# A change to a kernel

A Trainium2 kernel in Tile for eight cores. Each change is traced through the code before it is run; then its result is given, and at the end why.

## The inputs

From the reference program:

~~~python
D_MODEL = 1024
BATCH = 1
SEQ = 512
DEPTH = 2
CTX_LEN = 256
GRID_W = 64
N_HEADS = 16
N_KV_HEADS = 4
HEAD_DIM = 64
GROUP = N_HEADS // N_KV_HEADS
WINDOW = 128
BLOCK = 128
ROPE_BASE = 10000.0
ROPE_AXIS_DIM = HEAD_DIM // 2
GLA_HEADS = 4
GLA_DK = (D_MODEL // 2) // GLA_HEADS
GLA_DV = D_MODEL // GLA_HEADS
GLA_RANK = 16
GLA_NORMALIZER = 16.0
GLA_CHUNK = 64
D_FF = 4 * D_MODEL
N_MOD = 6
EPS = 1e-6
ATT_Q = N_HEADS * HEAD_DIM
ATT_KV = N_KV_HEADS * HEAD_DIM
GLA_K = GLA_HEADS * GLA_DK
GLA_V = GLA_HEADS * GLA_DV
IN_SIZES = (ATT_Q, ATT_KV, ATT_KV, GLA_K, GLA_K, GLA_V, GLA_V, 2 * GLA_RANK, D_MODEL, D_MODEL)
D_IN = ATT_Q + 2 * ATT_KV + 2 * GLA_K + 2 * GLA_V + 2 * GLA_RANK + 2 * D_MODEL
kernel_name = "hybrid_gqa_gla_prefix_dit"
NEG = -1e30
_drawn_inputs = setup_float32
def setup_float32(seed: int = 0) -> dict:
    key = jax.random.key(0)
    ks = jax.random.split(key, 20)
    nrm = lambda k, shape, s: jax.random.normal(k, shape, dtype=jnp.float32) * s
    D = D_MODEL
    return {
        "x": nrm(ks[0], (BATCH, SEQ, D), 1.0),
        "c": nrm(ks[1], (BATCH, D), 1.0),
        "ctx": nrm(ks[2], (BATCH, CTX_LEN, D), 1.0),
        "c_ctx": nrm(ks[3], (D,), 1.0),
        "w_mod": nrm(ks[4], (DEPTH, D, N_MOD * D), 0.5 * D ** -0.5),
        "b_mod": nrm(ks[5], (DEPTH, N_MOD * D), 0.02),
        "g_norm1": 1.0 + nrm(ks[6], (DEPTH, D), 0.1),
        "w_in": nrm(ks[7], (DEPTH, D, D_IN), D ** -0.5),
        "q_gain": 1.0 + nrm(ks[8], (DEPTH, HEAD_DIM), 0.1),
        "k_gain": 1.0 + nrm(ks[9], (DEPTH, HEAD_DIM), 0.1),
        "sink": nrm(ks[10], (DEPTH, N_HEADS), 0.5),
        "w_decay": nrm(ks[11], (DEPTH, 2, GLA_RANK, GLA_K), GLA_RANK ** -0.5),
        "b_decay": nrm(ks[12], (DEPTH, 2, GLA_K), 0.5),
        "gla_gain": 1.0 + nrm(ks[13], (DEPTH, GLA_DV), 0.1),
        "w_branch_attn": nrm(ks[14], (DEPTH, ATT_Q, D), ATT_Q ** -0.5),
        "w_branch_gla": nrm(ks[15], (DEPTH, GLA_V, D), GLA_V ** -0.5),
        "w_out": nrm(ks[16], (DEPTH, D, D), D ** -0.5),
        "g_norm2": 1.0 + nrm(ks[17], (DEPTH, D), 0.1),
        "w_ff1": nrm(ks[18], (DEPTH, D, D_FF), D ** -0.5),
        "w_ff2": nrm(ks[19], (DEPTH, D_FF, D), D_FF ** -0.5),
    }
def setup_float32(seed=0):
    import zlib
    import numpy as np
    out = dict(_drawn_inputs(seed))
    spreads = {}
    factors = {'q_gain': 8.0, 'k_gain': 8.0, 'sink': 8.0, 'gla_gain': 3.615}
    for name, (base, spread) in spreads.items():
        noise = np.random.default_rng([zlib.crc32(name.encode()), seed]).standard_normal(out[name].shape)
        drawn = base * np.exp(spread * noise) if base else spread * noise
        out[name] = jnp.asarray(drawn.astype(out[name].dtype))
    for name, factor in factors.items():
        out[name] = (out[name] * factor).astype(out[name].dtype)
    return out
def setup_inputs():
    return {k: jnp.asarray(v).astype(jnp.bfloat16) for k, v in setup_float32(0).items()}
~~~

## The kernel

This version passes the check below. Parts that the changes do not touch are left out, as marked.

~~~python
import ml_dtypes
import numpy as np
import concourse.bass as bass
from concourse import mybir
from concourse.kernels.custom_comms.mesh import tile_mesh_allgather_device, tile_mesh_alltoall_device
BF = mybir.dt.bfloat16
F16 = mybir.dt.float16
F32 = mybir.dt.float32
AF = mybir.ActivationFunctionType
ALU = mybir.AluOpType
AX = mybir.AxisListType
GROUPS = [list(range(8))]
EPS = 1e-6
ALL8 = ("core_a", "core_b", "hbm")
def input_shard_spec():
    return {
        "x": (None, None, ALL8),
        "ctx": (None, None, ALL8),
        "g_norm1": (None, ALL8),
        "g_norm2": (None, ALL8),
        "gla_gain": (None, "hbm"),
        "sink": (None, ALL8),
# ... lines 23 to 54 left out
class Stream:
    def __init__(self, name, T, v):
        self.name, self.T, self.v = name, T, v
        self.nt, self.nch = T // 128, T // 64
        self.subs = [self]
    def sub(self, t):
        n = self.nt // len(self.subs)
        return self.subs[t // n], t % n
def kernel(tc, ins, outs):
    from contextlib import ExitStack
    with ExitStack() as es:
        build(tc, ins, outs, es)
def build(tc, ins, outs, es):
    nc = tc.nc
    PE, V, S, SP = nc.tensor, nc.vector, nc.scalar, nc.sync
    cst = es.enter_context(tc.sbuf_pool(name="cst", bufs=1))
    wp = es.enter_context(tc.sbuf_pool(name="wp", bufs=1))
    ap_ = es.enter_context(tc.sbuf_pool(name="act", bufs=1))
    tp_ = es.enter_context(tc.sbuf_pool(name="tmp", bufs=1))
# ... lines 74 to 78 left out
    pid_s = nc.scalar.partition_id()
    def scoped(fn):
        def run(*a, **k):
            tag = "".join(x.name for x in a if isinstance(x, Stream))
            lay = "".join(str(x) for x in a[:1] if isinstance(x, int))
            with nc.named_scope(fn.__name__ + lay + tag):
                return fn(*a, **k)
        return run
    def T_(pool, shape, dt, name, bufs=None, tag=None):
        kw = {}
        if bufs:
            kw["bufs"] = bufs
        return pool.tile(shape, dt, name=name, tag=tag or name, **kw)
    def mm_tile(shape=None, dt=F32):
        return psm.tile(shape or [128, 512], dt, name="mm", tag="mm")
    def sc_tile(shape=None, dt=F32):
        return pss.tile(shape or [128, 512], dt, name="sc", tag="sc")
    def tp_tile(shape=None, dt=F32):
        return pst.tile(shape or [128, 512], dt, name="tp", tag="tp")
    X = Stream("x", 512, 0)
    C = Stream("c", 256, 1)
    X.subs = [Stream("x0", 256, 0), Stream("x1", 256, 0)]
    SUBS = [C] + X.subs
    t16, tbf = make_consts()
    cbf = T_(cst, [128, 896], BF, "cbf")
    c16 = T_(cst, [128, 896], F16, "c16")
    rows = T_(cst, [34, 128], BF, "rows")
    S.dma_start(out=rows[0:8, :], in_=ins["c"][0].rearrange("(k p) -> k p", p=128))
    S.dma_start(out=rows[8:16, :], in_=ins["c_ctx"].rearrange("(k p) -> k p", p=128))
    SP.dma_start(out=cbf[:, 0:384], in_=nc.inline_tensor(tbf, name="ctb")[:, 0:384])
    for l in range(2):
        S.dma_start(out=rows[16 + 6 * l:22 + 6 * l, :], in_=ins["b_mod"][l].rearrange("(j e p) -> j e p", e=8, p=128)[:, bass.ds(pid_s, 1), :])
    S.dma_start(out=rows[28:30, :], in_=ins["g_norm1"][:, :])
    S.dma_start(out=rows[30:32, :], in_=ins["g_norm2"][:, :])
    S.dma_start(out=rows[32:34, :], in_=ins["gla_gain"][:, :])
    xs = {}
    for s, key in ((C, "ctx"), (X, "x")):
        xs[s] = T_(tp_, [128, s.nt, 128], BF, "xs" + s.name, tag="kt0" + s.name)
        SP.dma_start(out=xs[s][:], in_=ins[key][0].rearrange("(t p) c -> p t c", p=128))
    loads = []
    SYNC = mybir.DependencyInfo(mybir.DependencyClass.Sync, mybir.DependencyReason.DATA)
    NOSYNC = mybir.DependencyInfo(mybir.DependencyClass.NoSync, mybir.DependencyReason.DATA)
    def wload(out, in_, after=None):
        i = SP.dma_start(out=out, in_=in_)
        if after is not None:
            tc.add_manual_dep(i.ins, after.ins.name, SYNC, reason="load after")
        if len(loads) >= 3:
            tc.add_manual_dep(i.ins, loads[-3].ins.name, SYNC, reason="bounded weight loads")
        loads.append(i)
    wmod, wtok, wfe, wa, wb, wo, w1, w2 = ({} for _ in range(8))
    def load_mod(l, js):
        src = ins["w_mod"][l].rearrange("(k p) c -> p k c", p=128)
        for j in js:
            wmod[l, j] = T_(wp, [128, 8, 128], BF, "wmod", bufs=6)
            wload(wmod[l, j][:], src[:, :, bass.ds(pid_sp * 128 + j * 1024, 128)])
    def load_tok(l):
        src = ins["w_in"][l].rearrange("(k p) c -> p k c", p=128)
        wtok[l] = T_(wp, [128, 8, 416], BF, "wtok")
        kv = pid_sp // 2
        for o, n, off in ((0, 128, pid_sp * 128), (128, 64, kv * 64 + 1024), (192, 32, 4608), (224, 64, kv * 64 + 1280),
                          (288, 128, pid_sp * 128 + 2560)):
            wload(out=wtok[l][:, :, o:o + n], in_=src[:, :, bass.ds(off, n)])
    def load_feat(l, after=None):
        src = ins["w_in"][l].rearrange("(k p) c -> p k c", p=128)
        wfe[l] = T_(wp, [128, 5, 8, 128], BF, "wfe")
        kv = pid_sp // 2
        offs = (kv * 128 + 1536, kv * 128 + 2048, pid_sp * 128 + 3584, pid_sp * 128 + 4640, pid_sp * 128 + 5664)
        for j in (1, 0, 2, 3, 4):
            wload(out=wfe[l][:, j], in_=src[:, :, bass.ds(offs[j], 128)], after=after)
    def load_rest(l):
        for d, nm, key in ((wa, "wa", "w_branch_attn"), (wb, "wb", "w_branch_gla"), (wo, "wo", "w_out")):
            d[l] = T_(wp, [128, 8, 128], BF, nm)
            wload(out=d[l][:], in_=ins[key][l].rearrange("(k p) c -> p k c", p=128))
        w1[l] = T_(wp, [128, 8, 512], BF, "w1")
        wload(out=w1[l][:], in_=ins["w_ff1"][l].rearrange("(k p) c -> p k c", p=128))
        w2[l] = T_(wp, [128, 4, 1024], BF, "w2")
        wload(out=w2[l][:], in_=ins["w_ff2"][l].rearrange("(k p) c -> p k c", p=128))
    load_mod(0, (1, 0))
    load_tok(0)
    id16 = c16[:, 0:128]
    idb = cbf[:, 0:128]
    trib = [cbf[:, 128:256], cbf[:, 256:384]]
    tri16 = [c16[:, 128:256], c16[:, 256:384]]
    mS = [cbf[:, 384:512], cbf[:, 512:640]]
    mT = [cbf[:, 640:768], cbf[:, 768:896]]
    idf = T_(cst, [128, 128], F32, "idf")
    V.tensor_copy(out=idf[:], in_=idb)
    ones = T_(cst, [128, 2], BF, "ones")
    V.memset(ones[:], 1.0)
    gain, wd, sink8, cosg, sing, gain16 = ({} for _ in range(6))
    GP = nc.gpsimd
    def layer_consts(l):
        gain[l] = T_(cst, [128, 192], BF, f"gain{l}")
        GP.dma_start(out=gain[l][:, 0:128].rearrange("p (h d) -> p h d", h=2), in_=ins["q_gain"][l:l + 1, :].unsqueeze(1).to_broadcast([128, 2, 64]))
        GP.dma_start(out=gain[l][:, 128:192], in_=ins["k_gain"][l:l + 1, :].to_broadcast([128, 64]))
        wd[l] = T_(cst, [128, 256], BF, f"wd{l}")
        V.memset(wd[l][:], 0.0)
        GP.dma_start(out=wd[l][64:80, 0:128], in_=ins["w_decay"][l, 0])
        GP.dma_start(out=wd[l][80:96, 128:256], in_=ins["w_decay"][l, 1])
        GP.dma_start(out=wd[l][96:97, :].rearrange("p (d c) -> p d c", d=2), in_=ins["b_decay"][l:l + 1])
        sk = T_(cst, [128, 2], BF, f"sk{l}")
        GP.dma_start(out=sk[:], in_=ins["sink"][l:l + 1, :].to_broadcast([128, 2]))
        sink8[l] = T_(cst, [128, 2], F32, f"sink8_{l}")
        V.tensor_scalar(out=sink8[l][:], in0=sk[:], scalar1=8.0, scalar2=None, op0=ALU.mult)
        gain16[l] = T_(cst, [128, 192], F16, f"g16_{l}")
        V.tensor_copy(out=gain16[l][:], in_=gain[l][:])
        cosg[l] = T_(cst, [128, 4, 192], F16, f"cosg{l}")
        sing[l] = T_(cst, [128, 4, 192], F16, f"sing{l}")
        for h in (0, 2):
            g = gain[l][:, h * 64:h * 64 + 64]
            V.tensor_tensor(out=cosg[l][:, :, h * 64:h * 64 + 64], in0=c16[:, 384:640].rearrange("p (t d) -> p t d", t=4),
                            in1=g.unsqueeze(1).to_broadcast([128, 4, 64]), op=ALU.mult)
            for f in range(2):
                for a in range(2):
                    o = a * 32 + f * 16
                    o2 = a * 32 + (1 - f) * 16
                    V.tensor_tensor(out=sing[l][:, :, h * 64 + o:h * 64 + o + 16],
                                    in0=c16[:, 640:896].rearrange("p (t d) -> p t d", t=4)[:, :, o:o + 16],
                                    in1=g[:, o2:o2 + 16].unsqueeze(1).to_broadcast([128, 4, 16]), op=ALU.mult)
        V.tensor_copy(out=cosg[l][:, :, 64:128], in_=cosg[l][:, :, 0:64])
        V.tensor_copy(out=sing[l][:, :, 64:128], in_=sing[l][:, :, 0:64])
    def rsqrt(t, scale):
        I32 = mybir.dt.int32
        n = 1
        for dim in t.shape[1:]:
            n *= dim
        tv = t[:] if len(t.shape) == 2 else t[:].rearrange("p a b -> p (a b)")
        y = T_(tp_, [128, 16], F32, "rsy", bufs=2)
        u = T_(tp_, [128, 16], F32, "rsu", bufs=2)
        yv, uv = y[:, 0:n], u[:, 0:n]
        V.tensor_scalar(out=tv, in0=tv, scalar1=scale, scalar2=EPS, op0=ALU.mult, op1=ALU.add)
        V.tensor_scalar(out=yv.bitcast(I32), in0=tv.bitcast(I32), scalar1=1, scalar2=None, op0=ALU.arith_shift_right)
        V.tensor_scalar(out=yv.bitcast(I32), in0=yv.bitcast(I32), scalar1=-1.0, scalar2=float(0x5f3759df), op0=ALU.mult, op1=ALU.add)
        for it in range(2):
            V.tensor_tensor(out=uv, in0=yv, in1=yv, op=ALU.mult)
            V.scalar_tensor_tensor(out=uv, in0=uv, scalar=-0.5, in1=tv, op0=ALU.mult, op1=ALU.mult)
            V.scalar_tensor_tensor(out=tv if it == 1 else yv, in0=uv, scalar=1.5, in1=yv, op0=ALU.add, op1=ALU.mult)
    pv = tp_tile([128, 34], BF)
    PE.transpose(pv[:], rows[:], idb[0:34, 0:34])
    cols = T_(cst, [128, 34], F32, "cols")
    V.tensor_copy(out=cols[:], in_=pv[:])
    hc = T_(cst, [128, 16], F32, "hc")
    V.tensor_scalar(out=hc[:], in0=cols[:, 0:16], scalar1=0.5, scalar2=None, op0=ALU.mult)
    th = T_(cst, [128, 16], F32, "th")
    S.activation(out=th[:], in_=hc[:], func=AF.Tanh)
    sc = T_(cst, [128, 16], BF, "scv")
    V.scalar_tensor_tensor(out=sc[:], in0=th[:], scalar=1.0, in1=hc[:], op0=ALU.add, op1=ALU.mult)
    gainh = T_(cst, [128, 2], F32, "gainh")
    V.tensor_scalar(out=gainh[:], in0=cols[:, 32:34], scalar1=0.5, scalar2=None, op0=ALU.mult)
    mods = {0: {}, 1: {}}
    def compute_mod(l, js):
        with nc.named_scope(f"mod{l}"):
            for j in js:
                pm = tp_tile([128, 2])
                for k in range(8):
                    PE.matmul(pm[:], wmod[l, j][:, k, :], sc[:].rearrange("p (v k) -> p k v", v=2)[:, k, :], start=(k == 0), stop=(k == 7))
                o = T_(cst, [128, 2], F32, f"mod{l}{j}")
                bias = cols[:, 16 + 6 * l + j:17 + 6 * l + j]
                if j in (1, 4):
                    n = j // 3
                    V.tensor_scalar(out=o[:], in0=pm[:], scalar1=bias, scalar2=1.0, op0=ALU.add, op1=ALU.add)
                    V.tensor_scalar(out=o[:], in0=o[:], scalar1=cols[:, 28 + 2 * n + l:29 + 2 * n + l], scalar2=None, op0=ALU.mult)
                elif j == 2:
                    V.tensor_scalar(out=o[:], in0=pm[:], scalar1=bias, scalar2=0.5, op0=ALU.add, op1=ALU.mult)
                else:
                    V.tensor_scalar(out=o[:], in0=pm[:], scalar1=bias, scalar2=None, op0=ALU.add)
                mods[l][j] = o
    def M(l, s, j):
        return mods[l][j][:, s.v:s.v + 1]
    xT = {}
    for s in SUBS:
        big, t0 = (C, 0) if s is C else (X, 2 * X.subs.index(s))
        p = tp_tile([128, s.T], BF)
        for t in range(2):
            PE.transpose(p[:, t * 128:(t + 1) * 128], xs[big][:, t0 + t, :], idb)
        xT[s] = T_(ap_, [128, s.T], F32, "xT" + s.name, bufs=2)
        V.tensor_copy(out=xT[s][:], in_=p[:])
    def exchange(out, in_, stream, **pat):
        with tc.collective(replica_groups=GROUPS, shared_outs=[out], sems=1, stream=stream) as cc:
            inc = cc.remote_dma_broadcast_einops(out, in_, remote_sem=cc.sems[0], **pat)
            cc.wait_inc(cc.sems[0], inc, acquire=[out])
    def allgather(out, in_, s):
        exchange(out, in_, s.name, repeat="R p f -> S p R f")
    def alltoall(out, in_, s):
        exchange(out, in_, s.name, rearrange="R p S f -> S p R f")
    def rows_bcast(rstd, s):
        pb = tp_tile([128, s.T])
        for t in range(s.nt):
            PE.matmul(pb[:, t * 128:(t + 1) * 128], rstd[:, t:t + 1].to_broadcast([128, 128]), idf[:], start=True, stop=True)
        return pb
    def tok_stats(s, sq, name):
        pq = tp_tile([128, s.nt])
        for t in range(s.nt):
            PE.matmul(pq[:, t:t + 1], sq[:, t * 128:(t + 1) * 128], ones[:, 0:1], start=True, stop=True)
        ssm = T_(tp_, [128, s.nt], F32, "ssm" + s.name, bufs=2)
        V.tensor_copy(out=ssm[:], in_=pq[:])
        sse = T_(tp_, [128, 8, s.nt], F32, "sse" + s.name, bufs=2)
        allgather(sse[:], ssm[:], s)
        return sse
    def norm_sq(s, x):
        sq = T_(tp_, [128, s.T], BF, "sq" + s.name)
        S.activation(out=sq[:], in_=x[:], func=AF.Square)
        return sq
    def norm_xa(s, x, A):
        xa = T_(tp_, [128, s.T], F32, "xa" + s.name)
        V.tensor_scalar(out=xa[:], in0=x[:], scalar1=A, scalar2=None, op0=ALU.mult)
        return xa
    @scoped
    def norm_stats(s, x, A):
        sq = norm_sq(s, x)
        sse = tok_stats(s, sq, "n")
        return norm_xa(s, x, A), sse
    def norm_apply(s, xa, rs, B):
        pb = rows_bcast(rs, s)
        V.tensor_tensor(out=xa[:], in0=xa[:], in1=pb[:], op=ALU.mult)
        hm = T_(tp_, [128, s.T], BF, "hm" + s.name)
        i = V.tensor_scalar(out=hm[:], in0=xa[:], scalar1=B, scalar2=None, op0=ALU.add)
        hh = T_(ap_, [128, 8, s.T], BF, "h" + s.name)
        allgather(hh[:], hm[:], s)
        return hh, i
    @scoped
    def norm_h(s, st, B):
        xa, sse = st
        tot = T_(tp_, [128, s.nt], F32, "tot" + s.name, bufs=2)
        V.tensor_reduce(out=tot[:], in_=sse[:].rearrange("p r t -> p t r"), axis=AX.X, op=ALU.add)
        rsqrt(tot, 1.0 / 1024)
        return norm_apply(s, xa, tot, B)[0]
# ... lines 306 to 314 left out
    def proj_feat(l, s, h, j):
        p = mm_tile([128, s.T])
        for i, u in enumerate(s.subs):
            for k in range(8):
                PE.matmul(p[:, i * u.T:(i + 1) * u.T], wfe[l][:, j, k, :], h[u][:, k, :], start=(k == 0), stop=(k == 7))
        return p
    @scoped
    def qkv(l, s, h, full):
        q0 = 0 if full else 128
        nh = 3 if full else 1
        raw = T_(tp_, [128, s.nt, 224], F32, "raw" + s.name, tag="raw" + s.name)
        for t in range(s.nt):
            p = mm_tile([128, 416])
            u, tt = s.sub(t)
            for k in range(8):
                PE.matmul(p[:, q0:416], h[u][:, k, tt * 128:(tt + 1) * 128], wtok[l][:, k, q0:416], start=(k == 0), stop=(k == 7))
            S.activation(out=raw[:, t, q0:224], in_=p[:, q0:224], func=AF.Copy)
            V.tensor_copy(out=VG[s][:, t, 64:256], in_=p[:, 224:416])
        rv = raw[:, :, q0:192].rearrange("p t (h d) -> p t h d", d=64)
        sq = T_(tp_, [128, s.nt, nh, 64], BF, "qsq" + s.name)
        V.tensor_tensor(out=sq[:], in0=rv, in1=rv, op=ALU.mult)
        ss = T_(tp_, [128, s.nt, nh], F32, "qss" + s.name)
        V.tensor_reduce(out=ss[:], in_=sq[:], axis=AX.X, op=ALU.add)
        rsqrt(ss, 1.0 / 64)
        zn = T_(tp_, [128, s.nt, 192], F16, "zn" + s.name)
        V.tensor_tensor(out=zn[:, :, q0:192].rearrange("p t (h d) -> p t h d", d=64), in0=rv,
                        in1=ss[:].unsqueeze(3).to_broadcast([128, s.nt, nh, 64]), op=ALU.mult)
        qr = T_(tp_, [128, s.nt, 224], F16, "qr" + s.name)
        S.activation(out=qr[:, :, 192:224], in_=raw[:, :, 192:224], func=AF.Copy)
        if s is X:
            t1 = T_(tp_, [128, s.nt, 192], F16, "rt1")
            V.tensor_tensor(out=t1[:], in0=zn[:], in1=cosg[l][:], op=ALU.mult)
            t2 = T_(tp_, [128, s.nt, 192], F16, "rt2")
            v4 = lambda a: a[:].rearrange("p t (g f i) -> p (t g) f i", f=2, i=16)
            for f in range(2):
                V.tensor_tensor(out=v4(t2)[:, :, f, :], in0=v4(zn)[:, :, 1 - f, :], in1=v4(sing[l])[:, :, f, :], op=ALU.mult)
            V.tensor_tensor(out=qr[:, :, 0:192], in0=t1[:], in1=t2[:], op=ALU.add)
        else:
            V.tensor_tensor(out=qr[:, :, q0:192], in0=zn[:, :, q0:192],
                            in1=gain16[l][:, q0:192].unsqueeze(1).to_broadcast([128, s.nt, 192 - q0]), op=ALU.mult)
        pk = tp_tile([96, s.T], F16)
        for t in range(s.nt):
            PE.transpose(pk[:, t * 128:(t + 1) * 128], qr[:, t, 128:224], id16)
        V.tensor_copy(out=KT[s][0:96, :], in_=pk[:])
        if not full:
            return None
        pq = tp_tile([128, s.T], F16)
        for t in range(s.nt):
            PE.transpose(pq[:, t * 128:(t + 1) * 128], qr[:, t, 0:128], id16)
        for hh in range(2):
            S.activation(out=QTt[s][0:64, :, hh, :], in_=pq[hh * 64:hh * 64 + 64, :].rearrange("p (t q) -> p t q", q=128), func=AF.Copy)
        return QTt[s]
    @scoped
    def attention(l, s, QT):
        res = {}
        mxs, kls = {}, {}
        for u in s.subs:
            mx = T_(tp_, [128, 3, 2, 2], F32, "mx", bufs=2)
            mxs[u] = mx
            for bb in range(2):
                b = s.subs.index(u) * 2 + bb
                kts = []
                if s is X:
                    lo, hi = max(b - 1, 0), min(b + 2, 4)
                    kts = [(X, t) for t in range(lo, hi)]
                    n = (hi - lo) * 128
                    for hh in range(2):
                        p = sc_tile()
                        PE.matmul(p[:, 0:n], QT[:, b, hh, :], KT[X][:, lo * 128:hi * 128], start=True, stop=False)
                        if b > 0:
                            PE.matmul(p[:, 0:128], idb, mS[0], start=False, stop=(b == 3))
                        if b < 3:
                            PE.matmul(p[:, n - 128:n], idb, mS[1], start=False, stop=True)
                        V.reduce_max(out=mx[:, 1, bb, hh:hh + 1], in_=p[:, 0:n], axis=AX.X)
                kls[b] = kts + [(C, 0), (C, 1)]
                p = sc_tile([128, 2, 256])
                for hh in range(2):
                    PE.matmul(p[:, hh, :], QT[:, b, hh, :], KT[C][:, :], start=True, stop=True)
                V.reduce_max(out=mx[:, 0, bb, :], in_=p[:], axis=AX.X)
        for u in s.subs:
            mx = mxs[u]
            nm = T_(tp_, [128, 2, 2], BF, "nm", bufs=2)
            skb = sink8[l][:].unsqueeze(1).to_broadcast([128, 2, 2])
            V.tensor_tensor(out=mx[:, 0], in0=mx[:, 0], in1=skb, op=ALU.max)
            if s is X:
                V.tensor_tensor(out=mx[:, 0], in0=mx[:, 0], in1=mx[:, 1], op=ALU.max)
            V.tensor_scalar(out=nm[:], in0=mx[:, 0], scalar1=-1.0, scalar2=None, op0=ALU.mult)
            V.tensor_tensor(out=mx[:, 2], in0=nm[:], in1=skb, op=ALU.add)
            esk = T_(tp_, [128, 2, 2], F32, "esk", bufs=2)
            S.activation(out=esk[:], in_=mx[:, 2], func=AF.Exp, scale=0.125)
            po = tp_tile([128, 4, 128])
            for bb in range(2):
                b = s.subs.index(u) * 2 + bb
                kts = kls[b]
                PT = T_(tp_, [128, 6, 256], BF, "PT", bufs=2)
                for i in range(0, len(kts), 2):
                    grp = kts[i:i + 2]
                    p = sc_tile([128, 2, 256])
                    for g, (ks, t) in enumerate(grp):
                        PE.matmul(p[:, g, :], KT[ks][:, t * 128:(t + 1) * 128], QT[:, b].rearrange("p h q -> p (h q)"), start=True, stop=False)
                        m = None
                        if ks is X and t == b - 1:
                            m = mT[0]
                        if ks is X and t == b + 1:
# ... lines 419 to 429 left out
            V.reciprocal(rc[:], rc[:])
            on = T_(tp_, [128, 4, 64], BF, "on", bufs=2)
            V.tensor_tensor(out=on[:], in0=po[:, :, 1:65], in1=rc[:].unsqueeze(2).to_broadcast([128, 4, 64]), op=ALU.mult)
            pt = tp_tile([128, 256], BF)
            for bb in range(2):
                PE.transpose(pt[:, bb * 128:(bb + 1) * 128], on[:, 2 * bb:2 * bb + 2, :].rearrange("p h d -> p (h d)"), idb)
            At = T_(tp_, [128, u.T], BF, "At" + u.name)
            V.tensor_copy(out=At[:], in_=pt[:])
            res[u] = T_(ap_, [128, 8, u.T], BF, "A" + u.name)
            allgather(res[u][:], At[:], u)
        return res
    lnst = {}
    def tanh(out, in_):
        i = S.activation(out=out, in_=in_, func=AF.Tanh, scale=0.5)
        tc.add_manual_dep(i.ins, lnst["last"].ins.name, NOSYNC, reason="table order")
    @scoped
    def gla_z(l, s):
        g16 = T_(tp_, [128, s.nt, 256], F16, "g16" + s.name)
        for t0 in range(0, s.nt, 2):
            pz = sc_tile([128, 2, 256])
            for t in (t0, t0 + 1):
                PE.matmul(pz[:, t - t0, :], KT[s][:, t * 128:(t + 1) * 128], wd[l][:], start=True, stop=True)
            y = T_(tp_, [128, 2, 256], F32, "zy")
            V.tensor_scalar(out=y[:], in0=pz[:], scalar1=-1.0, scalar2=40.0, op0=ALU.mult, op1=ALU.min)
            S.activation(out=y[:], in_=y[:], func=AF.Exp)
            lnst["last"] = S.activation(out=y[:], in_=y[:], func=AF.Ln, bias=1.0)
            V.scalar_tensor_tensor(out=g16[:, t0:t0 + 2, :], in0=pz[:], scalar=-1.0, in1=y[:], op0=ALU.mult, op1=ALU.max)
        return g16
    @scoped
    def gla_prep(l, s, h, full, g16):
        pk = proj_feat(l, s, h, 1)
        gk = T_(tp_, [128, s.T], BF, "gk" + s.name)
        S.activation(out=gk[:], in_=pk[:], func=AF.Copy)
        if full:
            pq = proj_feat(l, s, h, 0)
            gq = T_(tp_, [128, s.T], BF, "gq" + s.name)
            S.activation(out=gq[:], in_=pq[:], func=AF.Copy, scale=float(128 ** -0.5))
        r = dict(qin=[None, None], kin=[None, None], ktok=[None, None], dl=[None, None])
        for d in range(2):
            pb = sc_tile([128, s.T])
            for t in range(s.nt):
                PE.matmul(pb[:, t * 128:(t + 1) * 128], g16[:, t, d * 128:(d + 1) * 128], tri16[d], start=True, stop=True)
            dl = T_(tp_, [128, s.nch], F32, f"dl{d}" + s.name)
            S.activation(out=dl[:].unsqueeze(2), in_=pb[:].rearrange("p (c k) -> p c k", k=64)[:, :, (63 if d == 0 else 0):(64 if d == 0 else 1)], func=AF.Exp, scale=-1.0 / 16)
            em = T_(tp_, [128, s.T], BF, "em" + s.name)
            S.activation(out=em[:], in_=pb[:], func=AF.Exp, scale=1.0 / 16)
            if full:
                ep = T_(tp_, [128, s.T], BF, "ep" + s.name)
                S.activation(out=ep[:], in_=pb[:], func=AF.Exp, scale=-1.0 / 16)
                qin = T_(tp_, [128, s.T], BF, f"qin{d}" + s.name)
                V.tensor_tensor(out=qin[:], in0=gq[:], in1=ep[:], op=ALU.mult)
                r["qin"][d] = qin
            kin = T_(tp_, [128, s.T], BF, f"kin{d}" + s.name)
            V.tensor_tensor(out=kin[:], in0=gk[:], in1=em[:], op=ALU.mult)
            pt = tp_tile([128, s.T], BF)
            for t in range(s.nt):
                PE.transpose(pt[:, t * 128:(t + 1) * 128], kin[:, t * 128:(t + 1) * 128], idb)
            kt = T_(tp_, [128, s.T], BF, f"kt{d}" + s.name)
            V.tensor_copy(out=kt[:], in_=pt[:])
            r["kin"][d], r["ktok"][d], r["dl"][d] = kin, kt, dl
        return r
# ... lines 491 to 493 left out
    def gla_states(l, s, r, gs):
        for d in range(2):
            order = list(range(s.nch)) if d == 0 else list(range(s.nch - 1, -1, -1))
            pks = [sc_tile([128, s.nt, 128]) for _ in range(2)]
            for hf in range(2):
                for t in range(s.nt):
                    PE.matmul(pks[hf][:, t, :], r["ktok"][d][hf * 64:hf * 64 + 64, t * 128:(t + 1) * 128],
                              VG[s][hf * 64:hf * 64 + 64, t, 128:256], start=True, stop=True)
            for n, c in enumerate(order):
                kv = pks[c % 2][:, c // 2, :]
                U = T_(tp_, [128, 128], F32, f"U{d}", bufs=2)
                if gs.U[d] is None:
                    V.tensor_copy(out=U[:], in_=kv)
                else:
                    V.scalar_tensor_tensor(out=U[:], in0=gs.U[d][:], scalar=gs.dl[d], in1=kv, op0=ALU.mult, op1=ALU.add)
                gs.Sb[(s, d, c)] = gs.cur[d]
                dlc = r["dl"][d][:, c:c + 1]
                if not (s is X and n == s.nch - 1):
                    Sb = T_(tp_, [128, 128], BF, f"Sb{d}_{s.name}{c}")
                    S.activation(out=Sb[:], in_=U[:], func=AF.Copy, scale=dlc)
                    gs.cur[d] = Sb
                gs.U[d], gs.dl[d] = U, dlc
    @scoped
    def gla_out(l, s, h, r, gs):
        aT = [None, None]
        for d in range(2):
            pa = sc_tile([128, s.nt, 128])
            for t in range(s.nt):
                sl = slice(t * 128, (t + 1) * 128)
                PE.matmul(pa[:, t, :], r["kin"][d][:, sl], r["qin"][d][:, sl], start=True, stop=True)
            aT[d] = T_(tp_, [128, s.nt, 128], BF, f"aT{d}" + s.name)
            V.tensor_tensor(out=aT[d][:], in0=pa[:], in1=trib[d].unsqueeze(1).to_broadcast([128, s.nt, 128]), op=ALU.mult)
        pg = proj_feat(l, s, h, 2)
        tg = T_(tp_, [128, s.T], BF, "tg" + s.name)
        tanh(tg[:], pg[:])
        sil = T_(tp_, [128, s.T], BF, "sil" + s.name)
        V.scalar_tensor_tensor(out=sil[:], in0=tg[:], scalar=1.0, in1=pg[:], op0=ALU.add, op1=ALU.mult)
        po = tp_tile([128, s.T])
        for t in range(s.nt):
            sl = slice(t * 128, (t + 1) * 128)
            ops = []
            for d in range(2):
                ops.append((po[:, sl], VG[s][:, t, 128:256], aT[d][:, t, :]))
            for d in range(2):
                for hf in range(2):
                    c = 2 * t + hf
                    Sb = gs.Sb[(s, d, c)]
                    if Sb is not None:
                        cs = slice(c * 64, (c + 1) * 64)
                        ops.append((po[:, cs], Sb[:], r["qin"][d][:, cs]))
            for i, (o, a, bb) in enumerate(ops):
                PE.matmul(o, a, bb, start=(i == 0), stop=(i == len(ops) - 1), skip_group_check=True)
        sq = T_(tp_, [128, s.T], BF, "gsq" + s.name)
        S.activation(out=sq[:], in_=po[:], func=AF.Square)
        og = T_(tp_, [128, s.T], F32, "og" + s.name, tag="raw" + s.name)
        V.scalar_tensor_tensor(out=og[:], in0=po[:], scalar=gainh[:, l:l + 1], in1=sil[:], op0=ALU.mult, op1=ALU.mult)
        sse = tok_stats(s, sq, "g")
        tot = T_(tp_, [128, s.nt], F32, "tot" + s.name, bufs=2)
        pr = (pid_v // 2) * 2
        V.tensor_tensor(out=tot[:].unsqueeze(1), in0=sse[:, bass.ds(pr, 1), :], in1=sse[:, bass.ds(pr + 1, 1), :], op=ALU.add)
        rsqrt(tot, 1.0 / 256)
        pb = rows_bcast(tot, s)
        res = {}
        for i, u in enumerate(s.subs):
            G = T_(tp_, [128, u.T], BF, "G" + u.name, tag="hm" + u.name)
            sl = slice(i * u.T, (i + 1) * u.T)
            V.tensor_tensor(out=G[:], in0=og[:, sl], in1=pb[:, sl], op=ALU.mult)
            res[u] = T_(ap_, [128, 8, u.T], BF, "Ga" + u.name)
            allgather(res[u][:], G[:], u)
        return res
    @scoped
    def gates(l, s, h):
        ts = []
        for j in (3, 4):
            p = proj_feat(l, s, h, j)
            t = T_(tp_, [128, s.T], BF, f"gt{j}" + s.name)
            tanh(t[:], p[:])
            ts.append(t)
        return ts
    @scoped
    def branch(l, s, A, G, gt):
        y = T_(tp_, [128, s.T], BF, "y" + s.name)
        p = mm_tile([128, 2, s.T])
        for i, (w, a) in enumerate(((wa[l], A), (wb[l], G))):
            for k in range(8):
                PE.matmul(p[:, i, :], w[:, k, :], a[:, k, :], start=(k == 0), stop=(k == 7))
        t = T_(tp_, [128, 2, s.T], BF, "yt" + s.name)
        for i in range(2):
            V.scalar_tensor_tensor(out=t[:, i, :], in0=gt[i], scalar=1.0, in1=p[:, i, :], op0=ALU.add, op1=ALU.mult)
        V.tensor_tensor(out=y[:], in0=t[:, 0, :], in1=t[:, 1, :], op=ALU.add)
        Y = T_(ap_, [128, 8, s.T], BF, "Y" + s.name)
        allgather(Y[:], y[:], s)
        return Y
    @scoped
    def out_proj(l, s, Y):
        p = mm_tile([128, s.T])
        for k in range(8):
            PE.matmul(p[:], wo[l][:, k, :], Y[:, k, :], start=(k == 0), stop=(k == 7))
        x1 = T_(ap_, [128, s.T], F32, "xT" + s.name, bufs=2)
        V.scalar_tensor_tensor(out=x1[:], in0=p[:], scalar=M(l, s, 2), in1=xT[s][:], op0=ALU.mult, op1=ALU.add)
        xT[s] = x1
        return norm_stats(s, x1, M(l, s, 4))
    @scoped
    def ff(l, s, h2):
        fT = T_(tp_, [128, 4, s.T], BF, "fT" + s.name)
        for f in range(0, 4, 2):
            p = mm_tile([128, 2, s.T])
            for g in range(2):
                for k in range(8):
                    PE.matmul(p[:, g, :], w1[l][:, k, (f + g) * 128:(f + g + 1) * 128], h2[:, k, :], start=(k == 0), stop=(k == 7))
            rl = T_(tp_, [128, 2, s.T], BF, "rl" + s.name, tag="yt" + s.name)
            S.activation(out=rl[:], in_=p[:], func=AF.Relu)
            V.tensor_tensor(out=fT[:, f:f + 2, :], in0=rl[:], in1=rl[:], op=ALU.mult)
        snd = T_(ap_, [128, 8, s.T], BF, "A" + s.name)
        for r in range(0, 8, 2):
            p = mm_tile([128, 2, s.T])
            for g in range(2):
                for k in range(4):
                    PE.matmul(p[:, g, :], w2[l][:, k, (r + g) * 128:(r + g + 1) * 128], fT[:, k, :], start=(k == 0), stop=(k == 3))
            if r % 4 == 0:
                V.tensor_copy(out=snd[:, r:r + 2, :], in_=p[:])
            else:
                S.activation(out=snd[:, r:r + 2, :], in_=p[:], func=AF.Copy)
        rcv = T_(ap_, [128, 8, s.T], BF, "Y" + s.name)
        alltoall(rcv[:], snd[:], s)
        return rcv
    @scoped
    def ff_sum(l, s, rcv):
        p = mm_tile([128, s.T])
        for r in range(8):
            PE.matmul(p[:], idb, rcv[:, r, :], start=(r == 0), stop=(r == 7))
        x2 = T_(ap_, [128, s.T], F32, "xT" + s.name, bufs=2)
        V.scalar_tensor_tensor(out=x2[:], in0=p[:], scalar=M(l, s, 5), in1=xT[s][:], op0=ALU.mult, op1=ALU.add)
        xT[s] = x2
    @scoped
    def finish(s, i):
        xo = T_(tp_, [128, s.T], BF, "hm" + s.name)
        V.tensor_copy(out=xo[:], in_=xT[s][:])
# ... lines 632 to 635 left out
        V.tensor_copy(out=ot[:], in_=p[:])
# ... lines 637 to 642 left out
    st, h = {}, {}
    ALLS = Stream("a", 768, 0)
    with nc.named_scope("start"):
        sqa = T_(tp_, [128, 768], BF, "sqa", tag="rawx")
        for i, s in enumerate(SUBS):
            S.activation(out=sqa[:, i * 256:(i + 1) * 256], in_=xT[s][:], func=AF.Square)
        sse = tok_stats(ALLS, sqa, "n")
        xas = {s: norm_xa(s, xT[s], M(0, s, 1)) for s in SUBS}
        tot = T_(tp_, [128, 6], F32, "tota")
        V.tensor_reduce(out=tot[:], in_=sse[:].rearrange("p r t -> p t r"), axis=AX.X, op=ALU.add)
        rsqrt(tot, 1.0 / 1024)
        for i, s in enumerate(SUBS):
            h[s], last = norm_apply(s, xas[s], tot[:, 2 * i:2 * i + 2], M(0, s, 0))
    load_feat(0, after=last)
    SP.dma_start(out=c16[:], in_=nc.inline_tensor(t16, name="ct16")[:, :])
    SP.dma_start(out=cbf[:, 384:896], in_=nc.inline_tensor(tbf, name="ctb2")[:, 384:896])
    layer_consts(0)
    load_mod(0, (2, 3, 4, 5))
    load_rest(0)
    def post_steps(l, s, A, G, gt):
        Y = branch(l, s, A, G, gt)
        yield
        st = out_proj(l, s, Y)
        yield
        hh = norm_h(s, st, M(l, s, 3))
        yield
        rcv = ff(l, s, hh)
        yield
        ff_sum(l, s, rcv)
        if l == 1:
            finish(s, X.subs.index(s))
            return
        st = norm_stats(s, xT[s], M(1, s, 1))
        yield
        h[s] = norm_h(s, st, M(1, s, 0))
    for l in range(2):
        gs = GState()
        gs.U, gs.dl, gs.cur, gs.Sb = [None, None], [None, None], [None, None], {}
        fullC = l == 0
        QT, g16, gp, A, G, gt = {}, {}, {}, {}, {}, {}
        for s in (C, X):
            QT[s] = qkv(l, s, h, fullC or s is X)
            g16[s] = gla_z(l, s)
        if l == 0:
            compute_mod(0, (2, 3, 4, 5))
        for s in (C, X):
            gp[s] = gla_prep(l, s, h, fullC or s is X, g16[s])
            gla_states(l, s, gp[s], gs)
        for s in (X, C) if fullC else (X,):
            A.update(attention(l, s, QT[s]))
            G.update(gla_out(l, s, h, gp[s], gs))
            g = gates(l, s, h)
            for i, u in enumerate(s.subs):
                gt[u] = [t[:, i * u.T:(i + 1) * u.T] for t in g]
        if l == 0:
            load_mod(1, range(6))
            compute_mod(1, range(6))
            for _ in post_steps(l, C, A[C], G[C], gt[C]):
                pass
            layer_consts(1)
            load_tok(1)
            load_feat(1)
        runs = [post_steps(l, u, A[u], G[u], gt[u]) for u in X.subs]
        step = 0
        while runs:
            for r in list(runs):
                try:
                    next(r)
                except StopIteration:
                    runs.remove(r)
            step += 1
            if l == 0 and step == 4:
                load_rest(1)
~~~

## The check

Each version is built for the chip and then run in the instruction-level simulator with its race detector on. The run must end, and the outputs must be finite and agree with the reference within bounds. A version can fail by a data race, a semaphore race, a deadlock, NaN or inf, wrong values, a read of memory that it has not written, or a refusal by the build. The simulator fills memory that was never written with NaN and refuses most reads of bytes that still belong to an earlier tile. Tile gives a tile its slot at its first write; tiles of one tag take their slots in the order in which the code first writes them, while other ready work may be reordered; a deadlock over slots is found when the kernel is built.

## Change 1, to the kernel above

~~~diff
--- before.py
+++ after.py
@@ -99,18 +99,23 @@
     C = Stream("c", 256, 1)
     X.subs = [Stream("x0", 256, 0), Stream("x1", 256, 0)]
     SUBS = [C] + X.subs
+    SH = Stream("s", 256, 0)
     t16, tbf = make_consts()
     cbf = T_(cst, [128, 896], BF, "cbf")
     c16 = T_(cst, [128, 896], F16, "c16")
-    rows = T_(cst, [34, 128], BF, "rows")
+    rows = T_(cst, [26, 128], BF, "rows")
+    rowsb = T_(cst, [8, 128], BF, "rowsb")
+    ones = T_(cst, [128, 2], BF, "ones")
+    nc.vector.memset(ones[:], 1.0)
+    warm = T_(cst, [128, 2], F32, "warm")
+    S.activation(out=warm[:], in_=ones[:], func=AF.Tanh)
+    GP = nc.gpsimd
     S.dma_start(out=rows[0:8, :], in_=ins["c"][0].rearrange("(k p) -> k p", p=128))
     S.dma_start(out=rows[8:16, :], in_=ins["c_ctx"].rearrange("(k p) -> k p", p=128))
+    S.dma_start(out=rows[16:22, :], in_=ins["b_mod"][0].rearrange("(j e p) -> j e p", e=8, p=128)[:, bass.ds(pid_s, 1), :])
+    GP.dma_start(out=rows[22:24, :], in_=ins["g_norm1"][:, :])
+    GP.dma_start(out=rows[24:26, :], in_=ins["g_norm2"][:, :])
     SP.dma_start(out=cbf[:, 0:384], in_=nc.inline_tensor(tbf, name="ctb")[:, 0:384])
-    for l in range(2):
-        S.dma_start(out=rows[16 + 6 * l:22 + 6 * l, :], in_=ins["b_mod"][l].rearrange("(j e p) -> j e p", e=8, p=128)[:, bass.ds(pid_s, 1), :])
-    S.dma_start(out=rows[28:30, :], in_=ins["g_norm1"][:, :])
-    S.dma_start(out=rows[30:32, :], in_=ins["g_norm2"][:, :])
-    S.dma_start(out=rows[32:34, :], in_=ins["gla_gain"][:, :])
     xs = {}
     for s, key in ((C, "ctx"), (X, "x")):
         xs[s] = T_(tp_, [128, s.nt, 128], BF, "xs" + s.name, tag="kt0" + s.name)
@@ -163,21 +168,26 @@
     mT = [cbf[:, 640:768], cbf[:, 768:896]]
     idf = T_(cst, [128, 128], F32, "idf")
     V.tensor_copy(out=idf[:], in_=idb)
-    ones = T_(cst, [128, 2], BF, "ones")
-    V.memset(ones[:], 1.0)
     gain, wd, sink8, cosg, sing, gain16 = ({} for _ in range(6))
-    GP = nc.gpsimd
+    def late_rows():
+        S.dma_start(out=rowsb[0:6, :], in_=ins["b_mod"][1].rearrange("(j e p) -> j e p", e=8, p=128)[:, bass.ds(pid_s, 1), :])
+        S.dma_start(out=rowsb[6:8, :], in_=ins["gla_gain"][:, :])
+        pv = tp_tile([128, 8], BF)
+        PE.transpose(pv[:], rowsb[:], idb[0:8, 0:8])
+        V.tensor_copy(out=cols[:, 26:34], in_=pv[:])
+        V.tensor_scalar(out=gainh[:], in0=cols[:, 32:34], scalar1=0.5, scalar2=None, op0=ALU.mult)
     def layer_consts(l):
+        CQ = S if l == 0 else GP
         gain[l] = T_(cst, [128, 192], BF, f"gain{l}")
-        GP.dma_start(out=gain[l][:, 0:128].rearrange("p (h d) -> p h d", h=2), in_=ins["q_gain"][l:l + 1, :].unsqueeze(1).to_broadcast([128, 2, 64]))
-        GP.dma_start(out=gain[l][:, 128:192], in_=ins["k_gain"][l:l + 1, :].to_broadcast([128, 64]))
+        CQ.dma_start(out=gain[l][:, 0:128].rearrange("p (h d) -> p h d", h=2), in_=ins["q_gain"][l:l + 1, :].unsqueeze(1).to_broadcast([128, 2, 64]))
+        CQ.dma_start(out=gain[l][:, 128:192], in_=ins["k_gain"][l:l + 1, :].to_broadcast([128, 64]))
         wd[l] = T_(cst, [128, 256], BF, f"wd{l}")
         V.memset(wd[l][:], 0.0)
-        GP.dma_start(out=wd[l][64:80, 0:128], in_=ins["w_decay"][l, 0])
-        GP.dma_start(out=wd[l][80:96, 128:256], in_=ins["w_decay"][l, 1])
-        GP.dma_start(out=wd[l][96:97, :].rearrange("p (d c) -> p d c", d=2), in_=ins["b_decay"][l:l + 1])
+        CQ.dma_start(out=wd[l][64:80, 0:128], in_=ins["w_decay"][l, 0])
+        CQ.dma_start(out=wd[l][80:96, 128:256], in_=ins["w_decay"][l, 1])
+        CQ.dma_start(out=wd[l][96:97, :].rearrange("p (d c) -> p d c", d=2), in_=ins["b_decay"][l:l + 1])
         sk = T_(cst, [128, 2], BF, f"sk{l}")
-        GP.dma_start(out=sk[:], in_=ins["sink"][l:l + 1, :].to_broadcast([128, 2]))
+        CQ.dma_start(out=sk[:], in_=ins["sink"][l:l + 1, :].to_broadcast([128, 2]))
         sink8[l] = T_(cst, [128, 2], F32, f"sink8_{l}")
         V.tensor_scalar(out=sink8[l][:], in0=sk[:], scalar1=8.0, scalar2=None, op0=ALU.mult)
         gain16[l] = T_(cst, [128, 192], F16, f"g16_{l}")
@@ -213,10 +223,10 @@
             V.tensor_tensor(out=uv, in0=yv, in1=yv, op=ALU.mult)
             V.scalar_tensor_tensor(out=uv, in0=uv, scalar=-0.5, in1=tv, op0=ALU.mult, op1=ALU.mult)
             V.scalar_tensor_tensor(out=tv if it == 1 else yv, in0=uv, scalar=1.5, in1=yv, op0=ALU.add, op1=ALU.mult)
-    pv = tp_tile([128, 34], BF)
-    PE.transpose(pv[:], rows[:], idb[0:34, 0:34])
+    pv = tp_tile([128, 26], BF)
+    PE.transpose(pv[:], rows[:], idb[0:26, 0:26])
     cols = T_(cst, [128, 34], F32, "cols")
-    V.tensor_copy(out=cols[:], in_=pv[:])
+    V.tensor_copy(out=cols[:, 0:26], in_=pv[:])
     hc = T_(cst, [128, 16], F32, "hc")
     V.tensor_scalar(out=hc[:], in0=cols[:, 0:16], scalar1=0.5, scalar2=None, op0=ALU.mult)
     th = T_(cst, [128, 16], F32, "th")
@@ -224,7 +234,6 @@
     sc = T_(cst, [128, 16], BF, "scv")
     V.scalar_tensor_tensor(out=sc[:], in0=th[:], scalar=1.0, in1=hc[:], op0=ALU.add, op1=ALU.mult)
     gainh = T_(cst, [128, 2], F32, "gainh")
-    V.tensor_scalar(out=gainh[:], in0=cols[:, 32:34], scalar1=0.5, scalar2=None, op0=ALU.mult)
     mods = {0: {}, 1: {}}
     def compute_mod(l, js):
         with nc.named_scope(f"mod{l}"):
@@ -233,11 +242,11 @@
                 for k in range(8):
                     PE.matmul(pm[:], wmod[l, j][:, k, :], sc[:].rearrange("p (v k) -> p k v", v=2)[:, k, :], start=(k == 0), stop=(k == 7))
                 o = T_(cst, [128, 2], F32, f"mod{l}{j}")
-                bias = cols[:, 16 + 6 * l + j:17 + 6 * l + j]
+                bias = cols[:, 16 + 10 * l + j:17 + 10 * l + j]
                 if j in (1, 4):
                     n = j // 3
                     V.tensor_scalar(out=o[:], in0=pm[:], scalar1=bias, scalar2=1.0, op0=ALU.add, op1=ALU.add)
-                    V.tensor_scalar(out=o[:], in0=o[:], scalar1=cols[:, 28 + 2 * n + l:29 + 2 * n + l], scalar2=None, op0=ALU.mult)
+                    V.tensor_scalar(out=o[:], in0=o[:], scalar1=cols[:, 22 + 2 * n + l:23 + 2 * n + l], scalar2=None, op0=ALU.mult)
                 elif j == 2:
                     V.tensor_scalar(out=o[:], in0=pm[:], scalar1=bias, scalar2=0.5, op0=ALU.add, op1=ALU.mult)
                 else:
@@ -366,10 +375,9 @@
         return QTt[s]
     @scoped
     def attention(l, s, QT):
-        res = {}
         mxs, kls = {}, {}
         for u in s.subs:
-            mx = T_(tp_, [128, 3, 2, 2], F32, "mx", bufs=2)
+            mx = T_(tp_, [128, 3, 2, 2], F32, "mx", bufs=3)
             mxs[u] = mx
             for bb in range(2):
                 b = s.subs.index(u) * 2 + bb
@@ -391,7 +399,12 @@
                 for hh in range(2):
                     PE.matmul(p[:, hh, :], QT[:, b, hh, :], KT[C][:, :], start=True, stop=True)
                 V.reduce_max(out=mx[:, 0, bb, :], in_=p[:], axis=AX.X)
-        for u in s.subs:
+        return mxs, kls
+    @scoped
+    def att_out(l, s, QT, mk, us):
+        mxs, kls = mk
+        res = {}
+        for u in us:
             mx = mxs[u]
             nm = T_(tp_, [128, 2, 2], BF, "nm", bufs=2)
             skb = sink8[l][:].unsqueeze(1).to_broadcast([128, 2, 2])
@@ -449,11 +462,7 @@
             pz = sc_tile([128, 2, 256])
             for t in (t0, t0 + 1):
                 PE.matmul(pz[:, t - t0, :], KT[s][:, t * 128:(t + 1) * 128], wd[l][:], start=True, stop=True)
-            y = T_(tp_, [128, 2, 256], F32, "zy")
-            V.tensor_scalar(out=y[:], in0=pz[:], scalar1=-1.0, scalar2=40.0, op0=ALU.mult, op1=ALU.min)
-            S.activation(out=y[:], in_=y[:], func=AF.Exp)
-            lnst["last"] = S.activation(out=y[:], in_=y[:], func=AF.Ln, bias=1.0)
-            V.scalar_tensor_tensor(out=g16[:, t0:t0 + 2, :], in0=pz[:], scalar=-1.0, in1=y[:], op0=ALU.mult, op1=ALU.max)
+            lnst["last"] = S.activation(out=g16[:, t0:t0 + 2, :], in_=pz[:], func=AF.Softplus, scale=-1.0)
         return g16
     @scoped
     def gla_prep(l, s, h, full, g16):
@@ -592,17 +601,50 @@
         x1 = T_(ap_, [128, s.T], F32, "xT" + s.name, bufs=2)
         V.scalar_tensor_tensor(out=x1[:], in0=p[:], scalar=M(l, s, 2), in1=xT[s][:], op0=ALU.mult, op1=ALU.add)
         xT[s] = x1
-        return norm_stats(s, x1, M(l, s, 4))
+        snd = T_(tp_, [128, s.T + 2 * s.nt], BF, "sn" + s.name, tag="hm" + s.name)
+        sq = norm_sq(s, x1)
+        V.tensor_scalar(out=snd[:, 0:s.T], in0=x1[:], scalar1=M(l, s, 4), scalar2=None, op0=ALU.mult)
+        pq = tp_tile([128, s.nt])
+        for t in range(s.nt):
+            PE.matmul(pq[:, t:t + 1], sq[:, t * 128:(t + 1) * 128], ones[:, 0:1], start=True, stop=True)
+        V.tensor_copy(out=snd[:, s.T:].bitcast(F32), in_=pq[:])
+        xg = T_(ap_, [128, 8, s.T + 2 * s.nt], BF, "hh" + s.name, tag="h" + s.name)
+        allgather(xg[:], snd[:], s)
+        return xg
+    shift2 = {}
+    def ff_bias(l):
+        with nc.named_scope(f"ffb{l}"):
+            sh = T_(cst, [128, 2], BF, "shs")
+            V.tensor_copy(out=sh[:], in_=mods[l][3][:])
+            sa = T_(cst, [128, 8, 2], BF, "sha")
+            allgather(sa[:], sh[:], SH)
+            return sa
+    def ff_bias2(l, sa):
+        with nc.named_scope(f"ffb{l}"):
+            p = tp_tile([128, 4, 2])
+            for f in range(4):
+                for k in range(8):
+                    PE.matmul(p[:, f, :], w1[l][:, k, f * 128:(f + 1) * 128], sa[:, k, :], start=(k == 0), stop=(k == 7))
+            shift2[l] = T_(cst, [128, 4, 2], F32, f"shift2_{l}")
+            V.tensor_copy(out=shift2[l][:], in_=p[:])
     @scoped
     def ff(l, s, h2):
         fT = T_(tp_, [128, 4, s.T], BF, "fT" + s.name)
+        tot = T_(tp_, [128, s.nt], F32, "tot" + s.name, bufs=2)
+        V.tensor_reduce(out=tot[:], in_=h2[:, :, s.T:].bitcast(F32).rearrange("p r t -> p t r"), axis=AX.X, op=ALU.add)
+        rsqrt(tot, 1.0 / 1024)
+        rb = T_(tp_, [128, s.T], F32, "rb" + s.name, tag="xa" + s.name)
         for f in range(0, 4, 2):
             p = mm_tile([128, 2, s.T])
             for g in range(2):
                 for k in range(8):
-                    PE.matmul(p[:, g, :], w1[l][:, k, (f + g) * 128:(f + g + 1) * 128], h2[:, k, :], start=(k == 0), stop=(k == 7))
+                    PE.matmul(p[:, g, :], w1[l][:, k, (f + g) * 128:(f + g + 1) * 128], h2[:, k, 0:s.T], start=(k == 0), stop=(k == 7))
             rl = T_(tp_, [128, 2, s.T], BF, "rl" + s.name, tag="yt" + s.name)
-            S.activation(out=rl[:], in_=p[:], func=AF.Relu)
+            if f == 0:
+                S.activation(out=rb[:], in_=rows_bcast(tot, s)[:], func=AF.Copy)
+            V.tensor_tensor(out=rl[:], in0=p[:], in1=rb[:].unsqueeze(1).to_broadcast([128, 2, s.T]), op=ALU.mult)
+            for g in range(2):
+                S.activation(out=rl[:, g, :], in_=rl[:, g, :], func=AF.Relu, bias=shift2[l][:, f + g, s.v:s.v + 1])
             V.tensor_tensor(out=fT[:, f:f + 2, :], in0=rl[:], in1=rl[:], op=ALU.mult)
         snd = T_(ap_, [128, 8, s.T], BF, "A" + s.name)
         for r in range(0, 8, 2):
@@ -662,11 +704,9 @@
     def post_steps(l, s, A, G, gt):
         Y = branch(l, s, A, G, gt)
         yield
-        st = out_proj(l, s, Y)
+        xg = out_proj(l, s, Y)
         yield
-        hh = norm_h(s, st, M(l, s, 3))
-        yield
-        rcv = ff(l, s, hh)
+        rcv = ff(l, s, xg)
         yield
         ff_sum(l, s, rcv)
         if l == 1:
@@ -675,41 +715,78 @@
         st = norm_stats(s, xT[s], M(1, s, 1))
         yield
         h[s] = norm_h(s, st, M(1, s, 0))
-    for l in range(2):
+    def split(g):
+        return {u: [t[:, i * 256:(i + 1) * 256] for t in g] for i, u in enumerate(X.subs)}
+    def newstate():
         gs = GState()
         gs.U, gs.dl, gs.cur, gs.Sb = [None, None], [None, None], [None, None], {}
-        fullC = l == 0
-        QT, g16, gp, A, G, gt = {}, {}, {}, {}, {}, {}
-        for s in (C, X):
-            QT[s] = qkv(l, s, h, fullC or s is X)
-            g16[s] = gla_z(l, s)
-        if l == 0:
-            compute_mod(0, (2, 3, 4, 5))
-        for s in (C, X):
-            gp[s] = gla_prep(l, s, h, fullC or s is X, g16[s])
-            gla_states(l, s, gp[s], gs)
-        for s in (X, C) if fullC else (X,):
-            A.update(attention(l, s, QT[s]))
-            G.update(gla_out(l, s, h, gp[s], gs))
-            g = gates(l, s, h)
-            for i, u in enumerate(s.subs):
-                gt[u] = [t[:, i * u.T:(i + 1) * u.T] for t in g]
-        if l == 0:
-            load_mod(1, range(6))
-            compute_mod(1, range(6))
-            for _ in post_steps(l, C, A[C], G[C], gt[C]):
-                pass
-            layer_consts(1)
-            load_tok(1)
-            load_feat(1)
-        runs = [post_steps(l, u, A[u], G[u], gt[u]) for u in X.subs]
-        step = 0
-        while runs:
-            for r in list(runs):
-                try:
-                    next(r)
-                except StopIteration:
-                    runs.remove(r)
-            step += 1
-            if l == 0 and step == 4:
-                load_rest(1)
+        return gs
+    QT, g16, gp, A, G, gt = {}, {}, {}, {}, {}, {}
+    x0, x1 = X.subs
+    gs = newstate()
+    QT[C] = qkv(0, C, h, True)
+    g16[C] = gla_z(0, C)
+    QT[X] = qkv(0, X, h, True)
+    g16[X] = gla_z(0, X)
+    late_rows()
+    compute_mod(0, (2, 3, 4, 5))
+    sa = ff_bias(0)
+    gp[C] = gla_prep(0, C, h, True, g16[C])
+    gla_states(0, C, gp[C], gs)
+    gp[X] = gla_prep(0, X, h, True, g16[X])
+    mkC = attention(0, C, QT[C])
+    A.update(att_out(0, C, QT[C], mkC, [C]))
+    G.update(gla_out(0, C, h, gp[C], gs))
+    gla_states(0, X, gp[X], gs)
+    gt[C] = gates(0, C, h)
+    mkX = attention(0, X, QT[X])
+    pc = post_steps(0, C, A[C], G[C], gt[C])
+    next(pc)
+    A.update(att_out(0, X, QT[X], mkX, [x0]))
+    ff_bias2(0, sa)
+    next(pc)
+    G.update(gla_out(0, X, h, gp[X], gs))
+    A.update(att_out(0, X, QT[X], mkX, [x1]))
+    gt.update(split(gates(0, X, h)))
+    load_mod(1, range(6))
+    load_tok(1)
+    load_feat(1)
+    next(pc)
+    p0 = post_steps(0, x0, A[x0], G[x0], gt[x0])
+    p1 = post_steps(0, x1, A[x1], G[x1], gt[x1])
+    next(p0)
+    compute_mod(1, range(6))
+    next(pc)
+    next(p1)
+    layer_consts(1)
+    next(p0)
+    next(pc, None)
+    next(p1)
+    gs = newstate()
+    sa = ff_bias(1)
+    next(p0)
+    qkv(1, C, h, False)
+    g16[C] = gla_z(1, C)
+    next(p1)
+    load_rest(1)
+    next(p0)
+    gp[C] = gla_prep(1, C, h, False, g16[C])
+    next(p1)
+    next(p0, None)
+    gla_states(1, C, gp[C], gs)
+    next(p1, None)
+    QT[X] = qkv(1, X, h, True)
+    g16[X] = gla_z(1, X)
+    ff_bias2(1, sa)
+    gp[X] = gla_prep(1, X, h, True, g16[X])
+    gla_states(1, X, gp[X], gs)
+    mkX = attention(1, X, QT[X])
+    A.update(att_out(1, X, QT[X], mkX, [x0]))
+    G.update(gla_out(1, X, h, gp[X], gs))
+    A.update(att_out(1, X, QT[X], mkX, [x1]))
+    gt.update(split(gates(1, X, h)))
+    p0 = post_steps(1, x0, A[x0], G[x0], gt[x0])
+    p1 = post_steps(1, x1, A[x1], G[x1], gt[x1])
+    for _ in range(4):
+        next(p0, None)
+        next(p1, None)
~~~

### Trace

1. The diff in order.
- Setup: stream `SH`; `rows` shrinks to 26 rows, `rowsb` has 8; `ones` and `GP` move up; `warm` gets a Tanh.
- `late_rows` fills `cols[:, 26:34]` and `gainh`. `layer_consts(0)` issues its DMAs from ScalarE.
- `cols` indices become `16 + 10 * l + j` and `22 + 2 * n + l`.
- `attention` splits into maxima (`mx`, 3 slots) and `att_out`.
- `gla_z`: one Softplus replaces four instructions and tag `zy`.
- `out_proj` sends `snd` (tag `hm`) into `xg` (tag `h`); `ff_bias` and `ff_bias2` are new; `ff` normalises after the matmul (`rb`, tag `xa`).
- `post_steps` loses a yield; the layer loop becomes a straight list.

2. Do the column indices agree? `rows` 0..15 hold c and c_ctx, 16..21 `b_mod[0]`, 22..23 `g_norm1`, 24..25 `g_norm2`. For l=0, j=0..5 the bias is 16..21; for l=1 it is 26..31, which `rowsb[0:6]` supplies. The gains for j=1 are 22 and 23, for j=4 24 and 25. `rowsb[6:8]` lands in 32..33, read by `gainh`. All 34 columns have a writer.

3. Are late columns read before they are written? `late_rows()` stands before `compute_mod(0, (2, 3, 4, 5))` and before the first `gla_out`, the reader of `gainh`. Columns 26..31 are read only by `compute_mod(1, ...)`. The transpose takes 8 partitions with `idb[0:8, 0:8]`, output [128,8] in bf16, the input's dtype. The order is closed by that call.

4. Queue changes. The DMAs moved to ScalarE name destinations with the sources' shapes. The Trainium skill reserves casts and accumulating DMAs for GpSimd; these inputs and the tiles `gain`, `wd` and `sk` are all bf16, so no cast arises. `V.memset(wd[l][:], 0.0)` precedes the partial loads in code and the tracked overlap orders it. `warm` reads `ones` after its memset.

5. Do the `mx` slots suffice? `attention(0, C)` takes one and `att_out` consumes it. `attention(0, X)` takes two, both held across `next(pc)`, and x1's also across `ff_bias2` and `gla_out(0, X)`. No other `mx` is first written meanwhile. Layer 1 takes two more after both are read. At most two are live at once.

6. Softplus. Before: max(-z, ln(1 + exp(min(-z, 40)))). Now `func=AF.Softplus, scale=-1.0` gives ln(1 + exp(-z)), the same function. PSUM in, [128,2,256] fp16 in SBUF out, is legal for ScalarE. The page's function list is open-ended and does not name Softplus; the Trainium skill does not say which set holds it or how tight its fit is. `lnst["last"]` still names an ScalarE instruction, so the edge in `tanh` has a source. Formula correct; the function's support remains a residual risk.

7. Is the new feed-forward algebra equal? Old input: x·A·rstd + B, then w1. New: w1ᵀ(x·A) times rstd per token, plus w1ᵀB. `rows_bcast` puts rstd of token q in every partition, and tokens are the free axis of `p`, so multiplying by `rb` is right. `shift2[l][:, f + g, s.v:s.v + 1]` is [128,1] fp32, indexed by output block f+g and modulation v. For f=0: blocks 0,1; for f=2: blocks 2,3. `sa[:, k, :]` has rank k's 128 features, matching `w1[l][:, k, ...]`. `rl` rounds to bf16 once more, a small relative error.

8. Are the packed statistics sound? For T=256, nt=2, `snd` has 260 bf16 columns; columns 256..259 are two fp32 at byte 512. In `xg` the rank stride is 520 bytes, 130 fp32, so every bitcast start is 4-byte aligned. `h2[:, :, s.T:].bitcast(F32)` becomes [128,8,2]; the reduction over r yields [128,2]. All 260 columns are written: 0..255 by the scaling, the rest by the copy from `pq`. The exchange copies bf16 to bf16, so the halves keep their bits; only the fp32 view is computed on.

9. Could `xg` take slot `h` too soon? For C, readers of `h[C]` are `qkv`, `gla_prep`, `gla_out` and `gates(0, C, h)`; all precede the second `next(pc)`. For x0 and x1, `gates(0, X, h)` precedes the first `out_proj`. `ff` then reads `xg` before `norm_h` writes layer 1's `h`. Remote arrival goes through `shared_outs=[out]` and `acquire=[out]`. For tag `hm`: G, `sn`, `hm`, each used up before the next. `rb` in tag `xa` follows the start's xa and precedes the next `norm_stats`. Tiles of these tags do not hold each other in a cycle.

10. Run the generators. Layer 0 has four yields. `pc`: branch, out_proj, ff, ff_sum with norm_stats, then `next(pc, None)`. p0 and p1 get four bare calls and one with None each. Nothing raises StopIteration. Layer 1 has three yields, and four calls end at `finish`. `compute_mod(1)` precedes the fourth `next(pc)`, the first need of `M(1, s, 1)`.

11. Weights. `load_feat(1)` follows `gates(0, X, h)`, the last reader of `wfe[0]`. `load_tok(1)` follows both layer-0 `qkv` calls. `load_rest(1)` follows p1's third call, the last `ff` on `w1[0]`. `ff_bias2(0)` reads `w1[0]` earlier, and `ff_bias2(1)` comes after the reload. `load_mod(1)` needs six slots whose readers were `compute_mod(0)`, among them j 2..5 printed before; the (1, 0) call is in lines left out. The bounded-load edges only point backwards.

12. GLA state. Does delaying `gla_states(0, X)` lose the carry? C's U, `dl` and `Sb` have no new writer before it; layer 1's come after `gla_out(0, X)`. `qkv(1, C)` overwrites `KT[C]` and `VG[C]` after all their layer-0 readers. Layer 1 calls `newstate()` and runs C before X. The carry survives.

13. PSUM. `ff` holds one mm bank (2·256 fp32 = 2 KiB) while a tp tile makes `rb`; that chain needs no later mm tile. `ff_bias2` runs four closed groups in turn in one bank, so each `start` clears only finished groups. VectorE has one PSUM input in the new multiply, the limit the Trainium skill sets.

14. Weighing: no fault follows from the printed lines. The riskiest access is `xg` in the `h` slot, closed by `gates(0, X, h)` and `gates(0, C, h)` standing before every `out_proj`. Softplus support and the widening bitcast keep some doubt. The forecast is a pass.

Verdict before the run: it passes the check (chance of passing: 66 in 100).

### Result

The version produced NaN or inf.

~~~text
concourse.bass_interp.WorkerFailure: Worker process crashed during simulation: 1 (exit code 1), 2 (exit code 1), 3 (exit code 1), 5 (exit code 1), 6 (exit code 1), 7 (exit code 1), 8 (exit code 1)
Worker 1 raised bass_rust.NonfiniteError: snc_1195 has 2 nan elements, 0.006009615384615385%
(The other workers' errors are in this exception's `raised`, and on stderr.)
~~~

## Trying a fix

Worker 1's line names `snc_1195`: tag-free name `"sn" + s.name` for C, the send tile of `out_proj`. Two NaNs at 0.006009615384615385% means 2 of 33280 = 128·260 elements, the whole tile read as bf16. `V.tensor_copy(out=snd[:, s.T:].bitcast(F32), in_=pq[:])` stores finite fp32 sums, but `allgather(xg[:], snd[:], s)` reads them as bf16 halves. A low half is mantissa bits; with bits 14..7 all ones it is a bf16 NaN or inf. Among 256 low halves, roughly one such pattern is expected. The other workers' texts are not printed. A repair must send each sum as finite bf16 numbers while keeping precision. A rounded sum plus its remainder does so in the same four columns; `ff` must add both parts. No other printed exchange sends a bitcast payload.

~~~diff
--- before.py
+++ after.py
@@ -608,5 +608,6 @@
         for t in range(s.nt):
             PE.matmul(pq[:, t:t + 1], sq[:, t * 128:(t + 1) * 128], ones[:, 0:1], start=True, stop=True)
-        V.tensor_copy(out=snd[:, s.T:].bitcast(F32), in_=pq[:])
+        V.tensor_copy(out=snd[:, s.T:s.T + s.nt], in_=pq[:])
+        V.scalar_tensor_tensor(out=snd[:, s.T + s.nt:s.T + 2 * s.nt], in0=snd[:, s.T:s.T + s.nt], scalar=-1.0, in1=pq[:], op0=ALU.mult, op1=ALU.add)
         xg = T_(ap_, [128, 8, s.T + 2 * s.nt], BF, "hh" + s.name, tag="h" + s.name)
         allgather(xg[:], snd[:], s)
@@ -632,5 +633,8 @@
         fT = T_(tp_, [128, 4, s.T], BF, "fT" + s.name)
         tot = T_(tp_, [128, s.nt], F32, "tot" + s.name, bufs=2)
-        V.tensor_reduce(out=tot[:], in_=h2[:, :, s.T:].bitcast(F32).rearrange("p r t -> p t r"), axis=AX.X, op=ALU.add)
+        V.tensor_reduce(out=tot[:], in_=h2[:, :, s.T:s.T + s.nt].rearrange("p r t -> p t r"), axis=AX.X, op=ALU.add)
+        low = T_(tp_, [128, s.nt], F32, "low" + s.name, bufs=2, tag="tot" + s.name)
+        V.tensor_reduce(out=low[:], in_=h2[:, :, s.T + s.nt:s.T + 2 * s.nt].rearrange("p r t -> p t r"), axis=AX.X, op=ALU.add)
+        V.tensor_tensor(out=tot[:], in0=tot[:], in1=low[:], op=ALU.add)
         rsqrt(tot, 1.0 / 1024)
         rb = T_(tp_, [128, s.T], F32, "rb" + s.name, tag="xa" + s.name)
~~~

All 260 columns become true bf16 values, so finite sums give a finite payload. The rounded sum and remainder keep about 16 bits, ample for `rsqrt`. Send and receive widths are unchanged. `low` shares the two `tot` slots with this call's `tot`, and the tiles before that `tot` are consumed before it, so no space is added and no cycle arises; the subtraction reads PSUM once. The stop at C's first `out_proj` may have hidden a later race or a value error, which is the main remaining risk. Chance of passing: 83 in 100.

The patched version passed the check.

The pass confirms that sums split into finite bf16 parts end the NaN; it does not measure their rounding, and the patched version was not run on a chip. The patch removes the NaN patterns that the simulator refused; since the bytes were right before it, it mends nothing that a chip would have met. It gives up the exact fp32 sums and adds three VectorE instructions. Two corrections: the tile is not "tag-free" (`tag="hm" + s.name`), and bf16 parts are no "must": `tok_stats` sends `ssm` as F32.

## Why change 1 failed

The rule, borne out by the message and the runs together: a send such as this `allgather` tests its elements at the dtype of the access, whatever dtype they were stored with, and NaN among them stops the run. Before the change `tok_stats` sent the sums from `ssm` into `sse`, both F32, and `hm` held only bf16 values.

On a chip the same-dtype copy only moves bytes and `ff` reads the sums back as F32, so only the checker objects.

The trace in hindsight. Step 8 went wrong. It reached the exact place and stated the harmless part: "The exchange copies bf16 to bf16, so the halves keep their bits; only the fp32 view is computed on." That is right about the bytes. It assumed without checking that only arithmetic reads are tested for finiteness, although a version also fails when NaN turns up on the way. The printed code was enough to ask what bf16 value the low half of a sum can form.

Step 14 left doubt on "the widening bitcast" without following it. Its claim that `gates(0, X, h)` stands before every `out_proj` is also false: stream c's `out_proj`, in the second `next(pc)`, comes before that call. This did no harm, because that `xg` takes the slot of `h[C]`, whose readers end with `gates(0, C, h)`, as step 9 says.

Step 6's doubt about Softplus did not come true in the simulator: the patched version keeps that line and passes. Step 9's closing claim that the tags form no cycle was asserted, not traced; the patched version's build shows no deadlock there.

To carry over. When a change packs fp32 words into a bf16 tile, check the dtype of every access to those bytes, copies and sends included. A bf16 view of the low halves can read as NaN and stop the simulator, though the bytes are right.
